# A change to a kernel

A Trainium2 kernel in raw Bass. Each change is traced through the code before it is run; then its result is given, and at the end why.

## The inputs

From the reference program:

~~~python
D_MODEL = 2048
BATCH = 1
SEQ = 512
DEPTH = 1
DEC_BATCH = 1
DEC_SEQ = 32
PAST_LEN = 256
CHUNK = 64
EPS = 1e-6
GDN_HEADS = D_MODEL // 256
GDN_DK = 128
GDN_DV = 128
GDN_QK = GDN_HEADS * GDN_DK
GDN_VW = GDN_HEADS * GDN_DV
CONV_WIDTH = 4
CONV_DIM = 2 * GDN_QK + GDN_VW
ATT_HEADS = D_MODEL // 256
ATT_HD = 128
ATT_W = ATT_HEADS * ATT_HD
BAND_PREV = 8
BAND = (BAND_PREV + 1) * CHUNK
REL_CLIP = 128
N_REL = 2 * REL_CLIP + 1
IN_DIM = CONV_DIM + GDN_VW + 2 * GDN_HEADS + 4 * ATT_W + 2 * D_MODEL
kernel_name = 'hybrid_stream_gdn_bandattn_step'
_drawn_inputs = setup_inputs
def setup_inputs(seed: int = 0) -> dict:
    key = jax.random.key(seed)
    ks = jax.random.split(key, 24)
    f32 = jnp.float32
    n_cached = min(BAND_PREV * CHUNK, PAST_LEN)
    nrm = lambda k, shape, s: jax.random.normal(k, shape, f32) * s
    dt = jnp.exp(jax.random.uniform(ks[12], (DEPTH, GDN_HEADS), f32, np.log(1e-3), np.log(1e-1)))
    return {
        'x_prompt': nrm(ks[0], (BATCH, SEQ, D_MODEL), 1.0),
        'x_sample': nrm(ks[1], (DEC_BATCH, DEC_SEQ, D_MODEL), 1.0),
        'c_prompt': nrm(ks[2], (BATCH, D_MODEL), 1.0),
        'c_sample': nrm(ks[3], (DEC_BATCH, D_MODEL), 1.0),
        'state_conv': nrm(ks[4], (DEPTH, DEC_BATCH, CONV_WIDTH - 1, CONV_DIM), 1.0),
        'state_delta': nrm(ks[5], (DEPTH, DEC_BATCH, GDN_HEADS, GDN_DK, GDN_DV), 0.1),
        'cache_k': nrm(ks[6], (DEPTH, DEC_BATCH, n_cached, ATT_HEADS, ATT_HD), 1.0),
        'cache_v': nrm(ks[7], (DEPTH, DEC_BATCH, n_cached, ATT_HEADS, ATT_HD), 1.0),
        'norm_w': 1.0 + nrm(ks[8], (DEPTH, D_MODEL), 0.02),
        'ada_w': nrm(ks[9], (DEPTH, D_MODEL, 3 * D_MODEL), 0.5 * D_MODEL ** -0.5),
        'ada_b': nrm(ks[10], (DEPTH, 3 * D_MODEL), 0.02),
        'w_in': nrm(ks[11], (DEPTH, D_MODEL, IN_DIM), D_MODEL ** -0.5),
        'conv_w': nrm(ks[13], (DEPTH, CONV_WIDTH, CONV_DIM), 0.5),
        'gdn_a_log': jnp.log(jax.random.uniform(ks[14], (DEPTH, GDN_HEADS), f32, 1.0, 16.0)),
        'gdn_dt_bias': dt + jnp.log(-jnp.expm1(-dt)),
        'gdn_norm_w': 1.0 + nrm(ks[15], (DEPTH, GDN_DV), 0.02),
        'q_norm_w': 1.0 + nrm(ks[16], (DEPTH, ATT_HD), 0.02),
        'k_norm_w': 1.0 + nrm(ks[17], (DEPTH, ATT_HD), 0.02),
        'rel_bias': nrm(ks[18], (DEPTH, ATT_HEADS, N_REL), 0.3),
        'w_proj_a': nrm(ks[19], (DEPTH, GDN_VW, D_MODEL), GDN_VW ** -0.5),
        'w_proj_b': nrm(ks[20], (DEPTH, ATT_W, D_MODEL), ATT_W ** -0.5),
        'w_out': nrm(ks[21], (DEPTH, D_MODEL, D_MODEL), D_MODEL ** -0.5),
    }
def setup_inputs(seed=0):
    import zlib
    import numpy as np
    out = dict(_drawn_inputs(seed))
    spreads = {}
    factors = {'cache_k': 7.454,
     'cache_v': 5.854,
     'gdn_norm_w': 8.0,
     'q_norm_w': 8.0,
     'k_norm_w': 2.886,
     'rel_bias': 8.0}
    for name, (base, spread) in spreads.items():
        noise = np.random.default_rng([zlib.crc32(name.encode()), seed]).standard_normal(out[name].shape)
        drawn = base * np.exp(spread * noise) if base else spread * noise
        out[name] = __import__('jax').numpy.asarray(drawn.astype(out[name].dtype))
    for name, factor in factors.items():
        out[name] = (out[name] * factor).astype(out[name].dtype)
    return out
~~~

## The kernel

This version passes the check below. Parts that the changes do not touch are left out, as marked.

~~~python
from contextlib import ExitStack
import numpy as np
import concourse.bass as bass
from concourse import mybir
F32 = mybir.dt.float32
F32R = mybir.dt.float32r
ACT = mybir.ActivationFunctionType
ALU = mybir.AluOpType
AX = mybir.AxisListType
P = 128
D = 2048
NP = 512
NS = 32
N = NP + NS
HALF = N // 2
KT = D // P
HEADS = 8
NT = NP // P
CH = 64
NCH = NP // CH
EPS = 1e-6
QK = HEADS * P
COL_BA = 4 * QK
COL_B = COL_BA + 2 * HEADS
# ... lines 25 to 30 stand in the diff
PAST = 256
MASKED = -1e30
INV = 184
# ... lines 34 to 38 left out
def constants():
# ... lines 40 to 50 left out
        size = 2 ** level
        out[LEVEL2 + n] = (r // size == c // size) & (r // (size // 2) != c // (size // 2)) & (r > c)
    out[ROWS_A] = (r < CH) & (c >= 0)
# ... lines 54 to 62 stand in the diff
bz bnat_ps bnat bsq x_b y_b bk_y bkw bqn cache_load ct_ps ct bias_load bias btr_ps btr
qk sadd smax pexp pn pt_ps pt pv ob gb_z gb_e sgb k_out v_out cs_ps cs_sb cs_out
o_hi o_lo m_e m_sig mrg_a mrg m_hi m_lo f_g f_ps f_sb x_tail0 x_tail1 y_out0 y_out1
""".split()
class Link:
# ... lines 68 to 73 left out
    def loop(self, i, first, per):
        self.start, self.extra, self.per = self.n, (i - first) * per, per
    def end(self, times):
        assert self.n - self.start == self.per, (self.n - self.start, self.per)
        self.n, self.extra = self.start + self.per * times, 0
def again(h):
    return not (isinstance(h, int) and h == 0)
def is_last(j):
    return isinstance(j, int) and j == KT - 1
def hybrid_layer(nc, io):
    ctx = ExitStack()
    with ctx:
        def sb(name, shape, dt=F32, where=ctx):
            return where.enter_context(nc.sbuf_tensor(name, shape, dt))
# ... lines 88 to 94 stand in the diff
        Hl = sb("Hl", [P, KT, N], F32R)
        Of = sb("Of", [P, KT, N])
        raw = sb("raw", [P, RING, SLOT])
        whi = sb("whi", [P, RING, SLOT], F32R)
        wlo = sb("wlo", [P, RING, SLOT], F32R)
        eye = sb("eye", [P, P])
# ... lines 101 to 106 stand in the diff
        qnw_col = vecT[:, 0, 113:114]
        state_cols = vecT[:, 1, 0:72].rearrange("p (i b) -> p b i", i=3)
        adab_cols = vecT[:, 1, 72:120]
        NG = HEADS * (NT + 1)
        gsz = [P, HEADS, NT + 1]
        beta, gg, Gc, eG, egl = (sb(n, gsz) for n in ("beta", "gg", "Gc", "eG", "egl"))
        glb = sb("glb", [P, 2, HEADS, NT + 1])
        cs = sb("cs", [P, 6, 24])
        masks = ExitStack()
        con = sb("con", [P, NCONST, P], where=masks)
        begin = ExitStack()
# ... lines 118 to 124 stand in the diff
        ce = sb("ce", [P, 2 * KT], where=begin)
        xs = sb("xs", [P, 8], where=begin)
        hA = sb("hA", [P, KT, 2], where=begin)
        wba = sb("wba", [P, KT, 16], where=begin)
        wbs = sb("wbs", [P, 32 * KT + P - 32], F32R, where=begin)
        baT = sb("baT", [32, N], where=begin)
        bar = sb("bar", [P, NT + 1, 32], where=begin)
        bax = sb("bax", [P, 2 * HEADS, NT + 1], where=begin)
        dtb = sb("dtb", [P, 2, HEADS], where=begin)
        gt = [sb(f"gt{i}", gsz, where=begin) for i in range(6)]
        begin.close()
# ... lines 136 to 140 left out
        eT = sb("eT", [P, N + 3], where=heads)
# ... lines 142 to 162 left out
        sm = sb("sm", [P, 2, 4], where=heads)
        heads.close()
        bq, bk = q_nat, k_nat
# ... lines 166 to 172 stand in the diff
        masks.close()
        late = ExitStack()
        Oh = sb("Oh", [P, KT, N], F32R, where=late)
# ... lines 176 to 179 left out
        last = ExitStack()
        fo = sb("fo", [P, 2, N], where=last)
        xr = sb("xr", [P, 2, NT + 1, P], where=last)
        yo = sb("yo", [P, 2, NT + 1, P], where=last)
        last.close()
        w_in = io["w_in"].rearrange("o d n -> (o d) n")
        ada_w = io["ada_w"].rearrange("o d n -> (o d) n")
        wpa = io["w_proj_a"].rearrange("o d n -> (o d) n")
        wpb = io["w_proj_b"].rearrange("o d n -> (o d) n")
        w_out = io["w_out"].rearrange("o d n -> (o d) n")
# ... lines 190 to 200 left out
        def blocks_of(w, row0, col0, count=4):
            return w[row0:row0 + count * P, bass.ds(col0, P)].rearrange("(a p) n -> p a n", p=P)
        def split4(ap):
            return ap.rearrange("p (a n) -> p a n", a=4)
# ... lines 205 to 219 left out
            return cols.unsqueeze(2).to_broadcast([cols.shape[0], cols.shape[1], P])
        block = ctx.enter_context(nc.Block())
        SL_HEAD = 8 * KT
# ... lines 223 to 235 stand in the diff
            for c in range(2):
                for k in range(KT):
                    ada_slot(c, k, D * (1 - c))
            with sp.Fori(0, 3) as i:
                for half in range(2):
# ... lines 241 to 276 stand in the diff
            link(dve.tensor_scalar(t, t, -0.5, 1.5, ALU.mult, ALU.add))
            link(dve.tensor_tensor(y, y, t, ALU.mult))
        def run_head(steps, h, place):
# ... lines 280 to 285 left out
        def run_tail(steps, place):
            for at, step in steps:
                if at == place + GRID:
                    step(HEADS - 1)
        @block.scalar
        def _(act):
            link = Link(act, s["act_link"])
            act.add_instruction(mybir.InstLoadActFuncSet(name=nc.get_next_instruction_name(), act_func_set_id=EXP_LN_SET, engine=mybir.EngineType.Activation))
            def a_evac(i):
                def go(h):
                    pair = i % 2
                    act.wait_ge(s["used"], h * 32 + (SL_HEAD + 4 * (i + 1)))
                    if not again(h):
                        act.wait_ge(s["zeroed"], 1)
# ... lines 300 to 305 left out
                    act.copy(cin[:, 3 + NP:6 + NP], state_cols[:, h + 8 * i, :]).then_inc(s["cin_ready"], 1)
                return go
            def a_exp(i):
                def go(h):
# ... lines 310 to 312 left out
                    act.activation(eT[:, :], cacc[:, :], ACT.Exp, scale=-1.0).then_inc(s["exp_a"], 1)
                return go
            def evac_nat(ps_sem, sb_sem, dst, count, bank_a):
                def go(h):
                    act.wait_ge(s[ps_sem], h * 3 + count)
                    act.copy(dst[:, 0:NT, :], tiles(bank_a))
                    act.copy(dst[0:NS, NT, :], ps[0:NS, bank_a + 1, 0:P]).then_inc(s[sb_sem], 1)
# ... lines 320 to 331 left out
            def a_lnexp(x_sem, y_sem, lo, n):
# ... lines 333 to 337 left out
            def a_trev(dst, n):
                def go(h):
                    act.wait_ge(s["tr_a"], h * 4 + (1, 3, 4)[n])
                    if n < 2:
                        act.copy(dst[:, 0:NP], bank(G1))
                        act.copy(dst[:, NP:N], ps[:, G2, 0:NS]).then_inc(s["tra_act"], 1)
                    else:
                        act.copy(qgw[:, CH:CH + 4 * 256].rearrange("p (t n) -> p t n", n=256)[:, :, 0:P], tiles(G1))
                        act.copy(qgw[:, NCH * P + NS:NCH * P + 2 * NS], ps[:, G2, 0:NS]).then_inc(s["tra_act"], 1)
# ... lines 347 to 367 left out
            def a_o(n):
                def go(h):
# ... lines 370 to 372 left out
                    else:
                        c = n - 1
                        r0 = CH * (c % 2)
# ... lines 376 to 432 left out
            def b_exp(i):
                def go(h):
                    rows = P if i < NT else NS
# ... lines 436 to 440 left out
            def b_pt(i):
                def go(h):
# ... lines 443 to 447 left out
                    if i < NT:
                        n = (i + 1) * P
                        act.copy(PT[:, 0:n], ps[:, A2, 0:n]).then_inc(s["pt"], 1)
                    else:
                        act.copy(PT[:, 0:2 * NS], ps[:, A2, 0:2 * NS])
                        act.copy(PT[0:NS, 2 * NS:3 * NS], ps[0:NS, A2, 2 * NS:3 * NS]).then_inc(s["pt"], 1)
                return go
            def head_loads(h):
                if not again(h):
                    act.dma_start(kwb[:, :], bass.AP(io["k_norm_w"].tensor, io["k_norm_w"].offset, [[0, P], [1, P]])).then_inc(s["row_load"], 16)
# ... lines 458 to 464 left out
                rows = relx[h, :]
                act.dma_start(Bp[:, :], bass.AP(rows.tensor, rows.offset, [[1, P], [1, 2 * P]])).then_inc(s["bias_load"], 16)
# ... lines 467 to 493 left out
            act.dma_start(con[:, :, :], io["con"]).then_inc(s["c_load"], 16)
            act.dma_start(eye[:, :], io["con"][:, IDENT, :]).then_inc(s["c_load"], 16)
            act.dma_start(vrow[0:96, 0, :], io["conv_w"].rearrange("o i (b c) -> (o i b) c", c=P)).then_inc(s["c_load"], 16)
            act.dma_start(vrow[96:112, 0, :], io["norm_w"].rearrange("o (b c) -> (o b) c", c=P)).then_inc(s["c_load"], 16)
            act.dma_start(vrow[112:113, 0, :], io["gdn_norm_w"]).then_inc(s["c_load"], 16)
            act.dma_start(vrow[113:114, 0, :], io["q_norm_w"]).then_inc(s["c_load"], 16)
            act.dma_start(vrow[0:72, 1, :], io["state_conv"].rearrange("o b i (c d) -> (o b i c) d", d=P)).then_inc(s["c_load"], 16)
            act.dma_start(vrow[72:120, 1, :], io["ada_b"].rearrange("o (b c) -> (o b) c", c=P)).then_inc(s["c_load"], 16)
            act.dma_start(crow[0:KT, :], io["c_prompt"].rearrange("b (t d) -> (b t) d", d=P)).then_inc(s["c_load"], 16)
            act.dma_start(crow[KT:2 * KT, :], io["c_sample"].rearrange("b (t d) -> (b t) d", d=P)).then_inc(s["c_load"], 16)
# ... lines 504 to 510 left out
            act.dma_start(wba[:, :, :], w_in[:, COL_BA:COL_BA + 16].rearrange("(k p) n -> p k n", p=P)).then_inc(s["wba_load"], 16)
            for n, name in enumerate(("gdn_dt_bias", "gdn_a_log")):
                row = io[name]
                act.dma_start(dtb[:, n, :], bass.AP(row.tensor, row.offset, [[0, P], [1, HEADS]])).then_inc(s["row_load"], 16)
            for c in range(LEAD):
                split_hi(act, 0, c)
            act.wait_ge(s["cT_ps"], 1)
            act.copy(cv[:, :, :].rearrange("p k g -> p g k"), ps[:, G2, 0:2 * KT].rearrange("p (g k) -> p g k", g=2))
# ... lines 519 to 525 stand in the diff
                rows = rows_of(t)
                if k == 1:
                    act.wait_ge(s[f"x_load{t % 2}"], 16 * (t // 2 + 1))
                    act.activation(junk_rows(rows), split4(xn[t % 2][0:rows, :]), ACT.Square, accum_out=xs[0:rows, 0:1]).then_inc(s["x_ss"], 1)
                if k == 3:
                    act.wait_ge(s["x_e"], 2 * t + 1)
                    link(act.activation(xs[0:rows, 2:3], xs[0:rows, 1:2], ACT.Ln))
                    act.activation(xs[0:rows, 3:4], xs[0:rows, 2:3], ACT.Exp, scale=-0.5).then_inc(s["x_e"], 1)
                if k in (8, 10, 12, 14):
                    q = k // 2 - 4
                    act.wait_ge(s["xt_ps"], 4 * t + q + 1)
                    out = xT[:, 4 * q:4 * q + 4, t * P:t * P + rows]
                    act.copy(out, tiles(G1 + q % 2)[:, :, 0:rows]).then_inc(s["xt"], 1)
                if k == 14 and t + 2 <= NT:
                    x_in(t + 2)
            def h_high(k):
                act.wait_ge(s["h_full"], k + 1)
                act.activation(Hh[:, k, :], xT[:, k, :], ACT.Copy).then_inc(s["h_hi"], 1)
            for c in range(8):
                for k in range(KT):
# ... lines 546 to 550 left out
                    if c == 5 and k == 15:
                        act.wait_ge(s["wba_load"], 16)
                        act.activation(wbs2[:, :, 0, :], wba[:, :, :], ACT.Copy).then_inc(s["wba_hi"], 1)
            for k in range(12, KT):
                h_high(k)
            def beta_rows(h):
                act.wait_ge(s["ba_ps"], 1)
                act.copy(halves(baT[:, :]), ps[0:32, G1:G1 + 2, 0:HALF]).then_inc(s["baT"], 1)
            def beta_nat(h):
                act.wait_ge(s["ba_turn"], 1)
                act.copy(bar[:, 0:NT, :], ps[:, A1, 0:32 * NT].rearrange("p (t n) -> p t n", n=32))
                act.copy(bar[0:NS, NT, :], ps[0:NS, A1, 32 * NT:32 * NT + 32]).then_inc(s["ba_sb"], 1)
            def gate_exps(h):
                act.wait_ge(s["g_e1"], 1)
                link(act.activation(gt[0][:, :, :], bax[:, 0:HEADS, :], ACT.Exp, scale=-1.0))
                act.activation(gt[2][:, :, :], gt[1][:, :, :], ACT.Exp, scale=-1.0)
                act.activation(dtb[:, 1, :], dtb[:, 1, :], ACT.Exp).then_inc(s["g_e2"], 1)
            def gate_ln(h):
                act.wait_ge(s["g_e1"], 2)
                act.activation(gt[4][:, :, :], gt[3][:, :, :], ACT.Ln).then_inc(s["g_e3"], 1)
            def gate_sums(h):
                act.wait_ge(s["cum_ps"], 1)
                act.copy(Gc[:, :, :], ps[:, G2, 0:NG].rearrange("p (h t) -> p h t", h=HEADS))
                act.activation(eG[:, :, :], ps[:, G2, 0:NG].rearrange("p (h t) -> p h t", h=HEADS), ACT.Exp)
                act.copy(gt[0][:, :, :], ps[:, G2, NG:2 * NG].rearrange("p (h t) -> p h t", h=HEADS))
                act.activation(glb[:, :, :, :], ps[:, G2, 2 * NG:4 * NG].rearrange("p (a h t) -> p a h t", a=2, h=HEADS), ACT.Exp).then_inc(s["cum_sb"], 1)
# ... lines 577 to 598 stand in the diff
            act.wait_ge(s["cs_sb"], 1)
            pc = io["p_conv"].rearrange("o b i (c d) -> (o b i c) d", d=P)
            sc = io["s_conv"].rearrange("o b i (c d) -> (o b i c) d", d=P)
# ... lines 602 to 604 left out
            def branches_high(place):
                if place == 3:
                    act.wait_ge(s["oa"], HEADS)
                    act.wait_ge(s["ob"], 5 * HEADS)
                    act.wait_ge(s["s_out"], 32 * HEADS)
                    act.wait_ge(s["k_out"], 32 * HEADS)
                    act.wait_ge(s["v_out"], 32 * HEADS)
                    act.wait_ge(s["cs_out"], 16 * 3)
                    act.wait_ge(s["ada_cps"], 12)
                if 3 <= place < 3 + KT // 2:
                    for k in (2 * (place - 3), 2 * (place - 3) + 1):
                        act.activation(Oh[:, k, :], Of[:, k, :], ACT.Copy).then_inc(s["o_hi"], 1)
            def merged_high(k):
                act.wait_ge(s["used"], SL_OUT - 4)
                act.wait_ge(s["mrg"], k + 1)
                act.activation(Hh[:, k, :], Of[:, k, :], ACT.Copy).then_inc(s["m_hi"], 1)
            def merge(j):
                for place in range(24):
# ... lines 623 to 629 left out
                    for v in range(2):
                        if place == 8 * v + 8:
                            act.wait_ge(s["used"], j * 12 + SL_MERGE + 4 * (v + 1))
# ... lines 633 to 641 left out
            act.wait_ge(s["used"], SL_OUT)
            def out_load(j, b):
                act.dma_start(xr[:, b, 0:NT, :], x_p[:, bass.ds(j * P, P)].rearrange("(t p) d -> p t d", p=P)).then_inc(x_tail[b], 16)
                act.dma_start(xr[0:NS, b, NT, :], x_s[:, bass.ds(j * P, P)]).then_inc(x_tail[b], 16)
# ... lines 646 to 656 left out
            def store(j, b):
                act.wait_ge(s["f_sb"], j + 1)
                act.dma_start(y_p[:, bass.ds(j * P, P)].rearrange("(t p) d -> p t d", p=P), yo[:, b, 0:NT, :]).then_inc(y_out[b], 16)
                act.dma_start(y_s[:, bass.ds(j * P, P)], yo[0:NS, b, NT, :]).then_inc(y_out[b], 16)
# ... lines 661 to 683 left out
        def _(dve):
# ... lines 685 to 697 left out
            def inverse_in_parts(places, ready, use):
                def part(n):
# ... lines 700 to 791 left out
            def v_new(n):
                def go(h):
                    r0, rows, t = chunk(n)
# ... lines 795 to 801 left out
            def state(n):
                def go(h):
                    r0, rows, t = chunk(n)
# ... lines 805 to 821 left out
            def gate(e_sem, z, sem):
                def go(h):
                    dve.tensor_tensor(z[:, :], z[:, :], eT[:, 0:N], ALU.mult).then_inc(s[sem], 1)
# ... lines 825 to 843 left out
            def soft(i):
                def go(h):
                    rows, n = rows_of(i), keys_of(i)
# ... lines 847 to 860 left out
                    dve.tensor_tensor(p[:, n - width:n], ps[0:rows, A1, n - width:n], near, ALU.add).then_inc(s["sadd"], 1)
                    dve.wait_ge(s["sadd"], h * 5 + i + 1)
                    dve.tensor_reduce(sm[0:rows, i % 2, 0:1], p, AX.X, ALU.max, negate=True).then_inc(s["smax"], 1)
                return go
            def prob(i):
                def go(h):
                    rows = rows_of(i)
                    dve.wait_ge(s["pexp"], h * 5 + i + 1)
                    link(dve.reciprocal(sm[0:rows, i % 2, 2:3], sm[0:rows, i % 2, 1:2]))
                    dve.tensor_scalar(scores(i), scores(i), sm[0:rows, i % 2, 2:3], None, ALU.mult).then_inc(s["pn"], 1)
                return go
            def out_b(i):
                def go(h):
                    rows = rows_of(i)
# ... lines 875 to 878 left out
                    dve.tensor_tensor(Of[:, h + HEADS, cols], ps[:, A2, 0:rows], sgb[:, cols], ALU.mult).then_inc(s["ob"], 1)
# ... lines 880 to 890 left out
            steps += [(58 + 2 * max(n - 1, 0), v_new(n)) for n in range(9)] + [(59 + 2 * max(n - 1, 0), state(n)) for n in range(9)]
            steps += [(63 + 4 * i, soft(i)) for i in range(5)] + [(66 + 4 * i, prob(i)) for i in range(5)]
            steps += [(71 + 4 * i, out_b(i)) for i in range(5)]
# ... lines 894 to 900 stand in the diff
            link(dve.tensor_scalar(ce[:, :], ce[:, :], 1.0, None, ALU.add))
            link(dve.reciprocal(ce[:, :], ce[:, :]))
            dve.tensor_tensor(cvs[:, :, :], cv[:, :, :], ce[:, :].rearrange("p (g k) -> p k g", g=2), ALU.mult).then_inc(s["cT"], 1)
            dve.wait_ge(s["cw_hi"], 1)
            dve.tensor_tensor(cw4[:, :, 2:4], cvs[:, :, :], cw4[:, :, 0:2].bitcast(F32), ALU.subtract).then_inc(s["cw"], 1)
            def x_norm(t, k):
                rows = rows_of(t)
                if k == 2:
                    dve.wait_ge(s["x_ss"], t + 1)
                    dve.tensor_scalar(xs[0:rows, 1:2], xs[0:rows, 0:1], 1.0 / D, EPS, ALU.mult, ALU.add).then_inc(s["x_e"], 1)
                if k == 4:
                    dve.wait_ge(s["x_e"], 2 * t + 2)
                    rsqrt_newton(link, dve, xs[0:rows, 3:4], xs[0:rows, 1:2], xs[0:rows, 4:5])
# ... lines 914 to 920 stand in the diff
                                  adab_cols[:, blk:blk + 4].unsqueeze(2).to_broadcast([P, 4, 2]), ALU.add).then_inc(s["ada_col"], 1)
            def h_scale(q):
                ks = slice(4 * q, 4 * q + 4)
                dve.wait_ge(s["xt"], 4 * (NT + 1))
                dve.wait_ge(s["ada_col"], 2 * q + 2)
                link(dve.tensor_scalar(hA[:, ks, :], modT[:, KT + 4 * q:KT + 4 * q + 4, :], 1.0, None, ALU.add))
                link(dve.tensor_tensor(hA[:, ks, :], hA[:, ks, :], norm_col[:, ks].unsqueeze(2).to_broadcast([P, 4, 2]), ALU.mult))
            def h_block(k):
# ... lines 929 to 931 left out
                dve.tensor_scalar(xT[:, k, NP:N], xT[:, k, NP:N], hA[:, k, 1:2], modT[:, k, 1:2], ALU.mult, ALU.add).then_inc(s["h_full"], 1)
            def mod_cols(c):
                mod_col(c, 4 * (c // 2) + (KT if c % 2 == 0 else 0))
            for c in range(8):
                for k in range(KT):
# ... lines 937 to 945 left out
                    if c == 6 and k == 0:
                        dve.wait_ge(s["wba_hi"], 1)
                        dve.tensor_tensor(wbs2[:, :, 1, :], wba[:, :, :], wbs2[:, :, 0, :].bitcast(F32), ALU.subtract).then_inc(s["wba_lo"], 1)
# ... lines 949 to 953 left out
            def gate_in(h):
                dve.wait_ge(s["ba_sb"], 1)
                link(dve.tensor_tensor(bax[:, :, :], bar[:, :, 0:16].rearrange("p t n -> p n t"), bar[:, :, 16:32].rearrange("p t n -> p n t"), ALU.add))
                dve.wait_ge(s["row_load"], 32)
                link(dve.tensor_tensor(a_in, a_in, dtb[:, 0, :].unsqueeze(2).to_broadcast(gsz), ALU.add))
                link(dve.tensor_scalar(gt[1][:, :, :], a_in, -1.0, None, ALU.mult))
                dve.tensor_tensor(gt[1][:, :, :], gt[1][:, :, :], a_in, ALU.max).then_inc(s["g_e1"], 1)
            def gate_beta(h):
                dve.wait_ge(s["g_e2"], 1)
                link(dve.tensor_scalar(gt[0][:, :, :], gt[0][:, :, :], 1.0, None, ALU.add))
                dve.reciprocal(beta[:, :, :], gt[0][:, :, :])
                dve.tensor_scalar(gt[3][:, :, :], gt[2][:, :, :], 1.0, None, ALU.add).then_inc(s["g_e1"], 1)
            def gate_decay(h):
                dve.wait_ge(s["g_e1"], 2)
                stt(gt[5][:, :, :], gt[3][:, :, :], -1.0, gt[2][:, :, :], ALU.add, ALU.subtract)
                link(dve.reciprocal(gt[0][:, :, :], gt[3][:, :, :]))
                link(dve.tensor_tensor(gt[5][:, :, :], gt[5][:, :, :], gt[0][:, :, :], ALU.mult))
                dve.wait_ge(s["g_e3"], 1)
                link(dve.tensor_tensor(gt[4][:, :, :], gt[4][:, :, :], gt[5][:, :, :], ALU.subtract))
# ... lines 973 to 975 left out
                dve.memset(gg[2 * NS:P, :, NT], 0.0).then_inc(s["g_g"], 1)
            def gate_rest(h):
                dve.wait_ge(s["cum_sb"], 1)
# ... lines 979 to 1012 stand in the diff
                            dve.tensor_tensor(Ol[:, k, :], Of[:, k, :], Oh[:, k, :].bitcast(F32), ALU.subtract).then_inc(s["o_lo"], 1)
                    if is_last(j) and place >= 18:
                        for k in range(2 * (place - 18), 2 * (place - 18) + 2):
# ... lines 1016 to 1021 left out
                    if place == 20:
                        dve.wait_ge(s["used"], j * 12 + SL_MERGE + 10)
                        dve.wait_ge(s["m_sig"], j * 2 + 2)
                        dve.tensor_tensor(halves(tmp[:, :]), acc(0), halves(sg[0][:, :]), ALU.mult).then_inc(s["mrg_a"], 1)
                dve.wait_ge(s["used"], j * 12 + SL_MERGE + 12)
                link(dve.tensor_tensor(halves(sg[1][:, :]), acc(1), halves(sg[1][:, :]), ALU.mult))
                dve.tensor_tensor(Of[:, j, :], tmp[:, :], sg[1][:, :], ALU.add).then_inc(s["mrg"], 1)
            merge(0)
            with dve.Fori(1, KT - 1) as j:
                link.loop(j, 1, 3)
                merge(j)
            link.end(KT - 2)
            merge(KT - 1)
            for k in range(12, KT):
                merged_low(k)
            def out_unit(i, b, more):
# ... lines 1038 to 1044 stand in the diff
                        residual(i - 1, 1)
                dve.wait_ge(s["used"], j * 4 + SL_OUT + 4)
                if again(i):
# ... lines 1048 to 1052 left out
            def residual(i, b, first=False):
                dve.wait_ge(s["f_ps"], i * 2 + b + 1)
                dve.wait_ge(x_tail[b], i * 32 + 32)
                if again(i) and not first:
# ... lines 1057 to 1068 left out
        def _(pool):
# ... lines 1070 to 1076 left out
            def square_a(i):
                def go(h):
                    src = (q_nat, k_nat)[i]
# ... lines 1080 to 1084 left out
                    pool.tensor_tensor(sqb[:, :, :], src[:, :, :], src[:, :, :], mul).then_inc(s["sq_a"], 1)
# ... lines 1086 to 1090 left out
            def scaled(h):
# ... lines 1092 to 1094 left out
                for dst, src, c in ((qn, q_nat, SC_Q), (qg, q_nat, SC_QG), (kbg, k_nat, SC_KBG), (kg, k_nat, SC_KG)):
                    pool.tensor_tensor(dst[:, :, :], src[:, :, :], wide(st[:, c, :]), mul).then_inc(s["pool_a"], 1)
# ... lines 1097 to 1099 left out
            def zero_state(h):
                if again(h):
                    pool.wait_ge(s["s_out"], h * 32)
                pool.tensor_tensor(St[:, :], eye[:, :], eye[:, :], ALU.subtract).then_inc(s["s_zero"], 1)
# ... lines 1104 to 1123 left out
            def square_b(i):
                def go(h):
                    src = (bq, bk)[i]
# ... lines 1127 to 1143 left out
                pool.tensor_tensor(Hl[:, k, :], xT[:, k, :], Hh[:, k, :].bitcast(F32), ALU.subtract).then_inc(s["h_lo"], 1)
# ... lines 1145 to 1153 left out
            def body(h):
                for place in range(GRID):
                    if not again(h):
                        run_head([(16, gates_there)], h, place)
                    run_head(steps, h, place)
# ... lines 1159 to 1164 left out
        def _(pe):
            mm = pe.matmul
# ... lines 1167 to 1271 left out
            def chunk_new(n):
                def go(h):
# ... lines 1274 to 1277 left out
                    r0 = CH * ((n - 1) % 2)
                    o0, rows, t = CH - r0, CH, (n - 1) // 2
# ... lines 1280 to 1365 left out
            def products(base, c, half, Xh, Xl, k0, pair, start, stop):
                r = c % RING
                if half == 0:
                    pe.wait_ge(s["lo"], base + (c + 1))
                for n in range(2):
                    w = slice((2 * half + n) * P, (2 * half + n + 1) * P)
                    k = k0 + n
                    passes = [(whi, Xh), (whi, Xl), (wlo, Xh)]
                    for m, (weights, X) in enumerate(passes):
                        for a in range(2):
                            ins = mm(ps[:, 2 * pair + a, 0:HALF], weights[:, r, w], X[:, k, a * HALF:(a + 1) * HALF],
                                     start=start and n == 0 and m == 0, stop=stop and n == 1 and m == 2)
                if half == 1:
                    ins.then_inc(s["used"], 1)
            pe.wait_ge(s["c_load"], 16 * 10)
            turn(ps[:, A1, 0:114], vrow[0:114, 0, :], 114)
            turn(ps[:, A1, P:P + 120], vrow[0:120, 1, :], 120).then_inc(s["vec_ps"], 1)
            turn(ps[:, G2, 0:2 * KT], crow[:, :], 2 * KT).then_inc(s["cT_ps"], 1)
            def ada_slot(n, c, k):
                if n == 0:
                    pe.wait_ge(s["cw"], 1)
                if k == 0 and c >= 2:
                    pe.wait_ge(s["ada_row"], c - 1)
                pe.wait_ge(s["lo"], n + 1)
# ... lines 1390 to 1403 stand in the diff
                pe.wait_ge(s["x_n"], t + 1)
                if 4 * t + q >= 2:
                    pe.wait_ge(s["xt"], 4 * t + q - 1)
                for b in range(4):
                    k = 4 * q + b
                    ins = turn(ps[:, G1 + q % 2, b * P:b * P + rows], xn[t % 2][0:rows, k * P:(k + 1) * P], rows)
                ins.then_inc(s["xt_ps"], 1)
            for c in range(8):
                for k in range(KT):
                    ada_slot(KT * c + k, c, k)
# ... lines 1414 to 1418 left out
            def beta_rows(h):
                pe.wait_ge(s["wba_lo"], 1)
                pe.wait_ge(s["xt"], 4 * (NT + 1))
# ... lines 1422 to 1426 left out
                ins.then_inc(s["ba_ps"], 1)
            def beta_turn(h):
                pe.wait_ge(s["baT"], 1)
                for t in range(NT + 1):
                    rows = rows_of(t)
                    ins = turn(ps[0:rows, A1, 32 * t:32 * t + 32], baT[:, t * P:t * P + rows], 32)
                ins.then_inc(s["ba_turn"], 1)
            def cumulate(h):
                pe.wait_ge(s["g_g"], 1)
# ... lines 1436 to 1438 left out
                ins.then_inc(s["cum_ps"], 1)
            def pair_free(u, h):
                if u == 0 and again(h):
                    pe.wait_ge(s["bz"], h * 3)
                if u == 0 and not again(h):
                    pe.wait_ge(s["ada_row"], 8)
                if u == 1:
                    if again(h):
                        pe.wait_ge(s["gb_z"], h)
                    else:
                        pe.wait_ge(s["ada_col"], 8)
# ... lines 1450 to 1455 left out
            def body(h):
                for place in range(GRID):
                    u, part = divmod(place, 8)
                    if part == 0 and u > 0:
                        pair_free(u, h)
                    if place == 0:
                        pair_free(0, h)
                    if not again(h) and u == 0:
                        pe.wait_ge(s["h_lo"], 2 * part + 2)
                    products(h * 32 + SL_HEAD, place // 2, place % 2, Hh, Hl, 2 * part, u % 2, part == 0, part == 7)
                    if not again(h):
                        run_head([(8, beta_rows), (9, beta_turn), (13, cumulate)], h, place)
                    run_head(steps, h, place)
            body(0)
            with pe.Fori(1, HEADS) as h:
                body(h)
            for g in range(4 * KT):
# ... lines 1473 to 1479 stand in the diff
                if g % 2 == 0:
                    run_tail(steps, g // 2)
            mod_turn(11)
            pe.wait_ge(s["tails"], 3 * HEADS)
            csr = cs[:, :, :].rearrange("p i b -> p (i b)")
            pe.wait_ge(s["sadd"], 5 * HEADS)
            turn(ps[:, A1, 0:P], csr[:, 0:P])
            turn(ps[0:16, A1, P:2 * P], csr[:, P:P + 16]).then_inc(s["cs_ps"], 1)
            def merge(j):
                for u, (c0, count, Xh, Xl, k0) in enumerate(((0, 4, Hh, Hl, 0), (4, 4, Hh, Hl, 0), (8, 2, Oh, Ol, 0), (10, 2, Oh, Ol, 8))):
                    if u < 2:
                        if again(j):
                            pe.wait_ge(s["mrg_a" if u == 0 else "mrg"], j)
                        else:
                            pe.wait_ge(s["ada_row"] if u == 0 else s["ada_col"], 12)
                    else:
                        pe.wait_ge(s["m_e"], j * 2 + u - 1)
# ... lines 1497 to 1503 stand in the diff
            def out_turn(j, b):
                pe.wait_ge(s["f_g"], j + 1)
                if again(j):
                    pe.wait_ge(s["f_sb"], j)
                to_nat(fo[:, b, :], G1).then_inc(s["f_ps"], 1)
            def out_unit(i, b):
                j = i * 2 + b
                if again(i):
                    pe.wait_ge(s["f_g"], j - 1)
                else:
                    pe.wait_ge(s["mrg_a" if b == 0 else "mrg"], KT)
# ... lines 1515 to 1521 stand in the diff
            out_unit(0, 1)
            with pe.Fori(1, KT // 2) as i:
                out_unit(i, 0)
# ... lines 1525 to 1528 left out
_INS = ["x_prompt", "x_sample", "c_prompt", "c_sample", "state_conv", "state_delta", "cache_k", "cache_v", "norm_w", "ada_w",
        "ada_b", "w_in", "conv_w", "gdn_a_log", "gdn_dt_bias", "gdn_norm_w", "q_norm_w", "k_norm_w", "rel_bias", "w_proj_a",
        "w_proj_b", "w_out"]
_OUTS = {"y_prompt": (1, NP, D), "y_sample": (1, NS, D), "p_conv": (1, 1, 3, 3 * QK), "p_delta": (1, 1, HEADS, P, P),
         "p_k": (1, 1, NP, HEADS, P), "p_v": (1, 1, NP, HEADS, P), "s_conv": (1, 1, 3, 3 * QK),
         "s_delta": (1, 1, HEADS, P, P), "s_k": (1, 1, NS, HEADS, P), "s_v": (1, 1, NS, HEADS, P)}
def kernel(**inputs):
# ... lines 1536 to 1542 left out
    io = {n: nc.dram_tensor(f"in_{n}", a.shape, mybir.dt.from_np(a.dtype), kind="ExternalInput").ap() for n, a in arrays.items()}
    for n, shape in _OUTS.items():
        io[n] = nc.dram_tensor(f"out_{n}", shape, F32, kind="ExternalOutput").ap()
# ... lines 1546 to 1548 left out
~~~

## The check

Each version is built for the chip and then run in the instruction-level simulator with its race detector on. The run must end, and the outputs must be finite and agree with the reference within bounds. A version can fail by a data race, a semaphore race, a deadlock, NaN or inf, wrong values, a read of memory that it has not written, or a refusal by the build. The simulator fills memory that was never written with NaN and refuses most reads of bytes that still belong to an earlier tile.

## Change 1, to the kernel above

~~~diff
--- before.py
+++ after.py
@@ -25,6 +25,7 @@
 COL_M = COL_B + 4 * QK
 IN_DIM = COL_M + 2 * D
 RING = 4
+RING_START = 8
 SLOT = 512
 LEAD = 2
 GRID = 64
@@ -54,9 +55,9 @@
     out[ROWS_B] = (r >= CH) & (c >= 0)
     return np.ascontiguousarray(out.transpose(1, 0, 2))
 SEMAPHORES = """
-c_load x_load0 x_load1 wba_load row_load vec_ps vec_sb cT_ps cT_e cT cw_hi cw x_ss x_e x_n xt_ps xt ada_row ada_cps ada_col
-h_full h_hi h_lo wba_hi wba_lo cleared ba_ps baT ba_turn ba_sb g_e1 g_e2 g_e3 g_g cum_ps cum_sb cum_d gates zeroed
-hi lo used act_link dve_link pool_link
+c_load x_load0 x_load1 wba_load row_load vec_ps cT_ps cT_e cT cw_hi cw x_ss x_e x_n xt_ps xt ada_row ada_cps ada_col
+h_full h_hi h_lo wba_hi wba_lo ba_ps baT ba_turn ba_sb g_e1 g_e2 g_e3 g_g cum_ps cum_sb cum_d gates zeroed
+hi lo used act_link dve_link
 cin_ready conv_done exp_a act_ready bss tails nat_ps nat_a sq_a ss_a x_a y_a scal_a knb_a pool_a gbc tr_a tra_act tra_dve
 grow_ps diff et em mt_ps mt at_ps at m_ps m bm st0 lx_ps lx ly_ps ly lt_ps lt w_ps w_sb u_ps u_sb
 sa_ps vn sb_ps so ss_new s_load s_zero s_out sq_o x_o y_o on_o o_ps oa ga_z ga_e sga
@@ -88,7 +89,7 @@
         s = {n: ctx.enter_context(nc.semaphore(n)) for n in SEMAPHORES}
         x_tail = [s["x_tail0"], s["x_tail1"]]
         y_out = [s["y_out0"], s["y_out1"]]
-        landed = [ctx.enter_context(nc.semaphore(f"landed{r}")) for r in range(RING)]
+        landed = [ctx.enter_context(nc.semaphore(f"landed{r}")) for r in range(RING_START)]
         ps = ctx.enter_context(nc.psum_tensor("ps", [P, 8, 512], F32))
         G1, G2, A1, A2 = 4, 5, 6, 7
         Hh = sb("Hh", [P, KT, N], F32R)
@@ -101,6 +102,7 @@
         modT = sb("modT", [P, 3 * KT, 2])
         vecT = sb("vecT", [P, 2, P])
         cw = sb("cw", [P, 4 * KT + P - 4], F32R)
+        cvs = sb("cvs", [P, KT, 2])
         conv_cols = vecT[:, 0, 0:96].rearrange("p (i b) -> p b i", i=4)
         norm_col = vecT[:, 0, 96:112]
         gnw_col = vecT[:, 0, 112:113]
@@ -118,7 +120,6 @@
         xT = sb("xT", [P, KT, N], where=begin)
         xn = [sb(f"xn{i}", [P, D], where=begin) for i in range(2)]
         cv = sb("cv", [P, KT, 2], where=begin)
-        cvs = sb("cvs", [P, KT, 2], where=begin)
         mrow = sb("mrow", [4, SLOT], where=begin)
         vrow = sb("vrow", [P, 2, P], where=begin)
         crow = sb("crow", [2 * KT, P], where=begin)
@@ -166,7 +167,8 @@
         kT, qT, PT = knT, qnT, kbT
         Pb = [Xs, B0]
         csT = cacc[:, 0:2 * P].rearrange("p (a n) -> p a n", a=2)
-        mrows = [mrow, eT[0:4, 0:SLOT]]
+        mrows = [mrow, eT[0:2, 0:SLOT]]
+        raw_start = Of[:, :, :].rearrange("p k n -> p (k n)")[:, 0:RING_START * SLOT].rearrange("p (r n) -> p r n", n=SLOT)
         cw4 = cw[:, 0:4 * KT].rearrange("p (k c) -> p k c", c=4)
         wbs2 = wbs[:, 0:32 * KT].rearrange("p (k a n) -> p k a n", a=2, n=16)
         (SS_Q, SS_K, X_Q, X_K, Y_Q, Y_K, T_Q, T_K, SC_Q, SC_QG, SC_KB, SC_KBG, SC_KG) = range(13)
@@ -223,13 +225,16 @@
         SL_GATE = SL_HEAD + 32 * HEADS
         SL_MERGE = SL_GATE + 4 * KT
         SL_OUT = SL_MERGE + 12 * KT
+        LANDED_START = 16 * SL_HEAD // RING_START
+        SPLIT_MERGE = SL_MERGE - 4 * KT
+        SPLIT_OUT = SL_OUT - 4 * KT
         @block.sync
         def _(sp):
             def ada_slot(c, k, col):
-                r = k % RING
-                if not (isinstance(c, int) and c == 0 and k < RING):
-                    sp.wait_ge(s["lo"], c * KT + (k - RING + 1))
-                sp.dma_start(raw[:, r, :], ada_w[k * P:(k + 1) * P, bass.ds(col, SLOT)]).then_inc(landed[r], 16)
+                r = k % RING_START
+                if not (isinstance(c, int) and c == 0 and k < RING_START):
+                    sp.wait_ge(s["lo"], c * KT + (k - RING_START + 1))
+                sp.dma_start(raw_start[:, r, :], ada_w[k * P:(k + 1) * P, bass.ds(col, SLOT)]).then_inc(landed[r], 16)
             def slot(n, r, src):
                 sp.wait_ge(s["lo"], n - RING + 1)
                 sp.dma_start(split4(raw[:, r, :]), src).then_inc(landed[r], 16)
@@ -241,36 +246,58 @@
                     for k in range(KT):
                         ada_slot(i * 2 + 2 + half, k, i * SLOT + (SLOT + D * (1 - half)))
             unit_cols = [0, QK, 2 * QK, 3 * QK, COL_B, COL_B + QK, COL_B + 2 * QK, COL_B + 3 * QK]
-            with sp.Fori(0, HEADS) as h:
+            def head_slots(h, first):
                 for u, col in enumerate(unit_cols):
                     for k4 in range(4):
                         c = 4 * u + k4
-                        slot(h * 32 + (SL_HEAD + c), c % RING, blocks_of(w_in, 512 * k4, h * P + col))
+                        src = blocks_of(w_in, 512 * k4, h * P + col)
+                        if first and c < RING:
+                            sp.dma_start(split4(raw[:, c, :]), src).then_inc(landed[c], 16)
+                        else:
+                            slot(h * 32 + (SL_HEAD + c), c % RING, src)
+            head_slots(0, True)
+            with sp.Fori(1, HEADS) as h:
+                head_slots(h, False)
             for c in range(4):
                 for k in range(KT):
-                    ada_slot(SL_GATE // KT + c, k, 2 * D + c * SLOT)
-            def merge_slots(i):
+                    n = SL_GATE + KT * c + k
+                    sp.wait_ge(s["lo" if n < SL_GATE + RING else "used"], n - RING + 1)
+                    sp.dma_start(raw[:, k % RING, :], ada_w[k * P:(k + 1) * P, 2 * D + c * SLOT:2 * D + (c + 1) * SLOT]).then_inc(landed[k % RING], 16)
+            def merge_slots(i, first):
                 for c in range(12):
                     if c < 8:
                         src = blocks_of(w_in, 512 * (c % 4), i * P + (COL_M - P + D * (c // 4)))
                     else:
                         src = blocks_of(wpa if c < 10 else wpb, 512 * (c % 2), i * P - P)
-                    slot(i * 12 + (SL_MERGE - 12 + c), c % RING, src)
-            with sp.Fori(1, KT + 1) as i:
-                merge_slots(i)
+                    if first and c < RING:
+                        sp.wait_ge(s["used"], SL_MERGE + c - RING + 1)
+                        sp.dma_start(split4(raw[:, c, :]), src).then_inc(landed[c], 16)
+                    else:
+                        slot(i * 12 + (SPLIT_MERGE - 12 + c), c % RING, src)
+            merge_slots(1, True)
+            with sp.Fori(2, KT + 1) as i:
+                merge_slots(i, False)
             with sp.Fori(0, KT) as j:
                 for c in range(4):
-                    slot(j * 4 + SL_OUT + c, c, blocks_of(w_out, 512 * c, j * P))
+                    slot(j * 4 + SPLIT_OUT + c, c, blocks_of(w_out, 512 * c, j * P))
         def split_hi(act, base, c):
             r = c % RING
-            act.wait_ge(landed[r], base * (16 // RING) + ((c - r) * (16 // RING) + 16))
+            if isinstance(base, int) and base + c < SL_HEAD:
+                r0 = (base + c) % RING_START
+                act.wait_ge(landed[r0], 16 * ((base + c) // RING_START + 1))
+                src = raw_start[:, r0, :]
+            else:
+                act.wait_ge(landed[r], base * (16 // RING) + ((c - r - SL_HEAD) * (16 // RING) + 16 + LANDED_START))
+                src = raw[:, r, :]
             if not (isinstance(base, int) and base + c < RING):
                 act.wait_ge(s["used"], base + (c - RING + 1))
-            act.activation(whi[:, r, :], raw[:, r, :], ACT.Copy).then_inc(s["hi"], 1)
+            act.activation(whi[:, r, :], src, ACT.Copy).then_inc(s["hi"], 1)
         def split_lo(dve, base, c):
             r = c % RING
+            start = isinstance(base, int) and base + c < SL_HEAD
+            src = raw_start[:, (base + c) % RING_START, :] if start else raw[:, r, :]
             dve.wait_ge(s["hi"], base + (c + 1))
-            dve.tensor_tensor(wlo[:, r, :], raw[:, r, :], whi[:, r, :].bitcast(F32), ALU.subtract).then_inc(s["lo"], 1)
+            dve.tensor_tensor(wlo[:, r, :], src, whi[:, r, :].bitcast(F32), ALU.subtract).then_inc(s["lo"], 1)
         def rsqrt_newton(link, dve, y, x, t):
             link(dve.tensor_tensor(t, y, y, ALU.mult))
             link(dve.tensor_tensor(t, t, x, ALU.mult))
@@ -519,7 +546,7 @@
             act.activation(ce[:, :], ps[:, G2, 0:2 * KT], ACT.Exp, scale=-1.0).then_inc(s["cT_e"], 1)
             act.wait_ge(s["vec_ps"], 1)
             act.copy(vecT[:, 0, 0:114], ps[:, A1, 0:114])
-            act.copy(vecT[:, 1, 0:120], ps[:, A1, P:P + 120]).then_inc(s["vec_sb"], 1)
+            act.copy(vecT[:, 1, 0:120], ps[:, A1, P:P + 120])
             act.wait_ge(s["cT"], 1)
             act.activation(cw4[:, :, 0:2], cvs[:, :, :], ACT.Copy).then_inc(s["cw_hi"], 1)
             def x_work(t, k):
@@ -577,22 +604,23 @@
             def gate_last(h):
                 act.wait_ge(s["cum_d"], 1)
                 act.activation(egl[:, :, :], gt[1][:, :, :], ACT.Exp).then_inc(s["gates"], 1)
-            def body(h):
+            def body(h, last=False):
                 for place in range(GRID):
-                    if place % 2 == 0:
+                    if place % 2 == 0 and not (last and place // 2 + LEAD >= 32):
                         split_hi(act, h * 32 + SL_HEAD, place // 2 + LEAD)
                     if not again(h):
                         run_head([(9, beta_rows), (10, beta_nat), (11, gate_exps), (12, gate_ln), (14, gate_sums), (15, gate_last)], h, place)
                     run_head(steps, h, place)
             body(0)
-            with act.Fori(1, HEADS) as h:
+            with act.Fori(1, HEADS - 1) as h:
                 link.loop(h, 1, ACT_LINKS)
                 body(h)
-            link.end(HEADS - 1)
+            link.end(HEADS - 2)
+            body(HEADS - 1, True)
             for place in range(32):
-                split_hi(act, SL_GATE, 2 * place + LEAD)
-                split_hi(act, SL_GATE, 2 * place + 1 + LEAD)
                 run_tail(steps, place)
+            for c in range(LEAD):
+                split_hi(act, SL_MERGE, c)
             act.wait_ge(s["cs_ps"], 1)
             act.copy(csT[:, 0, :], ps[:, A1, 0:P])
             act.copy(csT[0:16, 1, :], ps[0:16, A1, P:2 * P]).then_inc(s["cs_sb"], 1)
@@ -894,7 +922,7 @@
             steps.sort(key=lambda x: x[0])
             dve.memset(bar[:, :, :], 0.0)
             dve.memset(cw[:, :].bitcast(F32), 0.0)
-            dve.memset(wbs[:, :].bitcast(F32), 0.0).then_inc(s["cleared"], 1)
+            dve.memset(wbs[:, :].bitcast(F32), 0.0)
             for c in range(LEAD):
                 split_lo(dve, 0, c)
             dve.wait_ge(s["cT_e"], 1)
@@ -914,7 +942,7 @@
                     dve.tensor_scalar(xn[t % 2][0:rows, :], xn[t % 2][0:rows, :], xs[0:rows, 3:4], None, ALU.mult).then_inc(s["x_n"], 1)
             def mod_row(c):
                 dve.wait_ge(s["used"], KT * (c + 1) if c < 8 else SL_GATE + KT * (c - 7))
-                dve.tensor_copy(mrows[c // 8][:, :], ps[0:4, c % 2, :]).then_inc(s["ada_row"], 1)
+                dve.tensor_copy(mrows[c // 8][:, :], ps[0:4 if c < 8 else 2, c % 2, :]).then_inc(s["ada_row"], 1)
             def mod_col(c, blk):
                 dve.wait_ge(s["ada_cps"], c + 1)
                 dve.tensor_tensor(modT[:, blk:blk + 4, :], ps[:, 2, 0:8].rearrange("p (b g) -> p b g", g=2),
@@ -979,34 +1007,35 @@
                 dve.tensor_tensor(gt[1][:, :, :], gt[0][:, :, :], Gc[:, :, :], ALU.subtract).then_inc(s["cum_d"], 1)
             def gates_there(h):
                 dve.wait_ge(s["gates"], 1)
-            def body(h):
+            def body(h, last=False):
                 for place in range(GRID):
-                    if place % 2 == 0:
+                    if place % 2 == 0 and not (last and place // 2 + LEAD >= 32):
                         split_lo(dve, h * 32 + SL_HEAD, place // 2 + LEAD)
                     if not again(h):
                         run_head([(10, gate_in), (11, gate_beta), (12, gate_decay), (15, gate_rest), (17, gates_there)], h, place)
                     run_head(steps, h, place)
             body(0)
-            with dve.Fori(1, HEADS) as h:
+            with dve.Fori(1, HEADS - 1) as h:
                 link.loop(h, 1, DVE_LINKS)
                 body(h)
-            link.end(HEADS - 1)
+            link.end(HEADS - 2)
+            body(HEADS - 1, True)
             for place in range(32):
-                split_lo(dve, SL_GATE, 2 * place + LEAD)
-                split_lo(dve, SL_GATE, 2 * place + 1 + LEAD)
                 run_tail(steps, place)
                 if place % 8 == 7:
                     mod_row(8 + place // 8)
                 if place % 8 == 1 and place > 8:
                     mod_col(8 + place // 8 - 1, 2 * KT + 4 * (place // 8 - 1))
             mod_col(11, 2 * KT + 12)
+            for c in range(LEAD):
+                split_lo(dve, SPLIT_MERGE, c)
             def merged_low(k):
                 dve.wait_ge(s["m_hi"], k + 1)
                 dve.tensor_tensor(Hl[:, k, :], Of[:, k, :], Hh[:, k, :].bitcast(F32), ALU.subtract).then_inc(s["m_lo"], 1)
             def merge(j):
                 for place in range(24):
                     if place % 2 == 0:
-                        split_lo(dve, j * 12 + SL_MERGE, place // 2 + LEAD)
+                        split_lo(dve, j * 12 + SPLIT_MERGE, place // 2 + LEAD)
                     if not again(j) and 3 <= place < 3 + KT // 2:
                         for k in (2 * (place - 3), 2 * (place - 3) + 1):
                             dve.wait_ge(s["o_hi"], k + 1)
@@ -1038,7 +1067,7 @@
                 j = i * 2 + b
                 for c in range(4):
                     if more or c + LEAD < 4:
-                        split_lo(dve, i * 8 + SL_OUT, 4 * b + c + LEAD)
+                        split_lo(dve, i * 8 + SPLIT_OUT, 4 * b + c + LEAD)
                     if c == 1 and b:
                         residual(i, 0)
                     if c == 1 and not b and again(i):
@@ -1390,14 +1419,21 @@
                 for m, weights in enumerate((whi, wlo)):
                     ins = mm(ps[:, c % 2, :], cw[:, 4 * k:4 * k + P], weights[:, n % RING, :], start=k == 0 and m == 0, stop=k == KT - 1 and m == 1)
                 ins.then_inc(s["used"], 1)
+            def gate_slot(n, c, k):
+                if k == 0:
+                    pe.wait_ge(s["ada_row"], c - 1)
+                r = n % RING
+                pe.wait_ge(landed[r], 16 * ((n - SL_HEAD) // RING + 1) + LANDED_START)
+                mm(ps[0:2, c % 2, :], cvs[:, k, :], raw[:, r, :], start=k == 0, stop=k == KT - 1).then_inc(s["used"], 1)
             def mod_turn(c):
                 pe.wait_ge(s["ada_row"], c + 1)
                 if c:
                     pe.wait_ge(s["ada_col"], c)
+                rows, parts = (4, 2) if c < 8 else (2, 1)
                 for b in range(4):
-                    for part in range(2):
-                        ins = mm(ps[:, 2, 2 * b:2 * b + 2], mrows[c // 8][:, b * P:(b + 1) * P], eye[0:4, 2 * part:2 * part + 2],
-                                 start=part == 0, stop=part == 1)
+                    for part in range(parts):
+                        ins = mm(ps[:, 2, 2 * b:2 * b + 2], mrows[c // 8][:, b * P:(b + 1) * P], eye[0:rows, 2 * part:2 * part + 2],
+                                 start=part == 0, stop=part == parts - 1)
                 ins.then_inc(s["ada_cps"], 1)
             def x_turn(t, q):
                 rows = rows_of(t)
@@ -1473,7 +1509,7 @@
                 c, k = 8 + g // KT, g % KT
                 if g == 0:
                     pe.wait_ge(s["bz"], 3 * HEADS)
-                ada_slot(SL_GATE + g, c, k)
+                gate_slot(SL_GATE + g, c, k)
                 if k == 3 and c > 8:
                     pe.wait_ge(s["gb_z"], HEADS)
                     mod_turn(c - 1)
@@ -1497,7 +1533,7 @@
                     for n in range(2 * count):
                         if u >= 2 and not again(j):
                             pe.wait_ge(s["o_lo"], k0 + 2 * n + 2)
-                        products(j * 12 + SL_MERGE, c0 + n // 2, n % 2, Xh, Xl, k0 + 2 * n, u % 2, n == 0, n == 2 * count - 1)
+                        products(j * 12 + SPLIT_MERGE, c0 + n // 2, n % 2, Xh, Xl, k0 + 2 * n, u % 2, n == 0, n == 2 * count - 1)
             merge(0)
             with pe.Fori(1, KT) as j:
                 merge(j)
@@ -1515,7 +1551,7 @@
                 for n in range(8):
                     if not again(i) and b == 0:
                         pe.wait_ge(s["m_lo"], 2 * n + 2)
-                    products(i * 8 + SL_OUT, 4 * b + n // 2, n % 2, Hh, Hl, 2 * n, b, n == 0, n == 7)
+                    products(i * 8 + SPLIT_OUT, 4 * b + n // 2, n % 2, Hh, Hl, 2 * n, b, n == 0, n == 7)
                     if n == 1 and (again(i) or b):
                         out_turn(j - 1, 1 - b)
             out_unit(0, 0)
~~~

### Trace

1. The hunks in order, with constants SL_HEAD=128, SL_GATE=384, SL_MERGE=448, SL_OUT=640.
 - `RING_START = 8` is added.
 - Semaphores `vec_sb`, `cleared` and `pool_link` go. `landed` grows from 4 to 8.
 - `cvs` moves from the `begin` area to a permanent tensor of 128 bytes per partition.
 - `mrows[1]` becomes 2 rows of `eT`. `raw_start` views the first 4096 elements of `Of` as 8 slots.
 - LANDED_START=256, SPLIT_MERGE=384, SPLIT_OUT=576.
 - sync: the start uses 8 slots, the first head is peeled, gate loads wait on `lo` then `used`, and the first merge trip is peeled.
 - `split_hi` and `split_lo` choose `raw_start` or `raw`.
 - ACT: one inc dropped, last head peeled, gate splits removed, two merge splits added.
 - DVE: one inc dropped, `mod_row` copies 2 rows for c>=8, last head peeled, `SPLIT_*` bases.
 - PE: `gate_slot` in fp32, `mod_turn` with 2 rows, `SPLIT_*` bases.

2. Semaphore names. 151 names plus 8 `landed` make 159; the Trainium skill's architecture page gives 256 on the core, of which some are reserved. No printed line uses the three removed names except the removed incs. ACT's and pool's left-out lines cannot be checked for them. Removing an increment with no printed wait changes no order.

3. Does `cvs` hold valid bytes when the gates read it? DVE writes it at the `cT` increment, then writes `cw`. PE waits `cw` >= 1 at slot 0, long before `gate_slot`. The tensor is no longer under a reused area, so the bytes survive.

4. `raw_start` over `Of`. 4096 of 8704 elements cover rows 0 to 6 and part of 7. Printed writers of `Of` come in head steps (`out_b`, rows 8 up) and in merge. DVE's own `split_lo` of slot 127 precedes its head steps and follows ACT's read through `hi`. The body of `junk_rows` is left out, so its target cannot be judged; no printed line places it in `Of`.

5. Do the `landed` totals agree? Each of 8 start semaphores gets 128/8=16 loads, 256 in total. `split_hi` for slot 128: base=0, c=128 gives (128-0-128)*4+16+256=272, the 17th load of `landed[0]`. Slot 132 gives 288. Slot 384 in `gate_slot`: 16*(256//4+1)+256=1296, and the 64 head loads per semaphore give 256+1024=1280 before it. Merge slot 448: 1792-512+272=1552, with 16 gate loads per semaphore giving 1280+256=1536 before it. All exact.

6. Split counts. `hi` and `lo` reach 384 after the heads, because the last body skips c=32 and 33. Merge slot 0 makes 385, matching SPLIT_MERGE+1. Merge ends at 576, which is SPLIT_OUT. `used` still rises by one in each of the 64 gate slots. ACT's merge split 0 waits `used` >= 445, and slot 380 was the last reader of `whi[0]`, so it is free. The ACT splits inside merge and the output are left out; unchanged SL_MERGE bases fit `used` and `landed`.

7. Could the gate loads overwrite bytes still read? Slots 384 to 387 wait `lo` >= 381 to 384, so both engines have read the old `raw`. Slot 388 waits `used` >= 385, after PE has read slot 384. Merge slot 448 waits `used` >= 445; slot 452 waits `lo` >= 385. Each previous occupant has been consumed, and its load therefore landed.

8. Could the new order hang? ACT's early merge splits need `used` 445 and 446, which PE reaches in the gate loop after ACT has run all its tails. DVE's matching splits follow `mod_col(11)`, and PE issues `mod_turn(11)` first. `link.end(HEADS - 2)` matches six trips of `Fori(1, HEADS - 1)`, and body 7 counts on from there. No cycle appears.

9. Operands and values. `gate_slot` multiplies fp32 [128,2] by fp32 [128,512] into one bank, with `start` on k=0. `mod_turn` uses two rows against `eye[0:2, 0:2]` with start and stop in one matmul. Bank ownership rests on the `bz` wait for banks 0 and 1, and on `ada_row` for reuse. These close.

10. Start ring. Slot n in 8 to 127 waits `lo` >= n-7, so slot n-8, the last user of the same `landed[n % 8]`, has landed and been split. Slot 8: `lo` >= 1. Slot 64: `lo` >= 57. Slot 127: `lo` >= 120. Each semaphore has one load outstanding at a time.

11. Peeled head. Is that still true at slot 128? `head_slots(0, True)` runs, for c<4, `sp.dma_start(split4(raw[:, c, :]), src).then_inc(landed[c], 16)` with no wait. The bytes are safe: `raw` has had no user. The semaphore is different. `landed[0]` was last given to slot 120. The newest sync wait is slot 127's `lo` >= 120, which covers slots 0 to 119 only. So slot 120 may still be in flight when slot 128 is issued on the same semaphore; likewise 121/129, 122/130 and 123/131.

12. The consumer of slot 120 is ACT: `act.wait_ge(landed[r0], 16 * ((base + c) // RING_START + 1))` = 16*(15+1)=256. Before it, `landed[0]` stands at 240. The missing 16 can come from slot 120, or partly from slot 128. Could the common queue order them? The Trainium skill's DMA page states that completion is not FIFO per issuing engine, and that two in-flight DMAs sharing one semaphore can let a wait pass before the earlier has landed. No line closes it: ACT's wait for slot 120 does not precede the issue of slot 128. The old `slot(n, r, src)` waited `lo` >= n-3, which did.

13. Remaining shared use: slots 132 up wait `lo` >= 129, after slot 128 is split. Semaphores 4 to 7 carry only start loads. The fault is limited to four waits, for slots 120 to 123.

14. Weighing. Counts, slot reuse, fp32 gates and order hold. The four peeled loads leave a wait that two DMAs' increments can meet. It stands on every schedule as a missing order, while stale data would need late DMAs. The forecast is a semaphore race on `landed[0]` to `landed[3]`; the doubt is whether same-queue DMAs are treated as ordered.

Verdict before the run: it fails with a semaphore race (chance of passing: 22 in 100).

### Result

The version failed with a semaphore race.

~~~text
SemaphoreRace: SP (I-379) increments semaphore 248:landed0 from 256 to 272 and is not ordered after Activation (I-1478)'s wait for it >= 256, which can be met by SP (I-320) (incremented it to 256) and also by this update: on hardware the wait may pass after either.
~~~

## Trying a fix

Steps 11 and 12 found it: SP I-379 is slot 128 (256 to 272), I-320 is slot 120, and Activation's wait for 256 is slot 120's. The peeled branch needs `lo` >= 121 + c, enough for order, looser than the old `lo` >= 125 + c.

~~~diff
--- before.py
+++ after.py
@@ -253,4 +253,5 @@
                         src = blocks_of(w_in, 512 * k4, h * P + col)
                         if first and c < RING:
+                            sp.wait_ge(s["lo"], SL_HEAD + c - RING_START + 1)
                             sp.dma_start(split4(raw[:, c, :]), src).then_inc(landed[c], 16)
                         else:
~~~

`lo` >= 121 to 124 follows DVE's split of slots 120 to 123, which follows ACT's `hi` and its wait on `landed`, so each new increment is ordered after that wait. Those splits need no later load, so no cycle arises, and no count or space changes. The peeled merge loads already wait on `used`. The main risk is a later fault hidden by the early stop: gate loop, merge bases or fp32 gates, whose printed counts agree. Chance of passing: 85 in 100.

The patched version passed the check.

The run confirms the patch: the four loads now come after the waits for slots 120 to 123, and no later fault shows; the patched version was not run on a chip. It cures the fault. `lo` also waits for DVE's split, where ACT's `hi` would order enough. It gives up issuing these loads with no wait, but keeps the peel and the larger start ring. No other load in the printed lines has this fault.

## Why change 1 failed

The rule is in the message and the Trainium skill's DMA page: with two DMAs in flight on one semaphore, a wait can pass before the first has landed. Before the change `slot` guarded these loads: slot 128 followed the split of slot 124, its predecessor on `landed[0]` in the ring of four. A chip could split stale bytes; not run.

The trace in hindsight. Steps 11 and 12 decided it, and they hold.

Step 2 is false: "151 names plus 8 `landed` make 159". The printed list after the change has 148 names, so the sum is 156; 151 is the count before the three removals. It stays under the 256 on the core, of which some are reserved.

The result settles step 14's doubt: a later load's increment is not treated as ordered after an earlier load's increment because both were issued on the SP queue. The bodies behind steps 4 (`junk_rows`) and 6 (ACT's merge splits) were left out; the pass of the patched version shows no simulator fault there.

To carry over. When a ring of DMA slots changes size or its first trips are peeled without waits, check for each load that its increment is ordered after the wait for the previous load on the same semaphore, or after that load's own increments, even if the two write different buffers.
